# A change to a kernel

A Trainium2 kernel in Tile for eight cores. Each change is traced through the code before it is run; then its result is given, and at the end why.

## The inputs

From the reference program:

~~~python
D_MODEL = 1024
BATCH = 1
SEQ = 512
DEPTH = 1
CHUNK = 64
NORM_EPS = 1e-6
GDN_HEADS = 4
GDN_DK = 64
GDN_DV = 64
GDN_CONV = 4
DIFF_HEADS = 4
DIFF_DV = 64
DIFF_DQK = DIFF_DV // 2
Q_BLOCK = 128
SGU_GROUPS = 4
SGU_DG = 64
SGU_LEN = 128
SWA_HEADS = 4
SWA_KV_HEADS = 2
SWA_DH = 64
WINDOW = 128
WIN_CHUNKS = WINDOW // CHUNK
N_EXPERTS = 16
N_EXPERT_GROUPS = 4
EXPERTS_PER_GROUP = N_EXPERTS // N_EXPERT_GROUPS
TOP_K = 2
D_EXPERT = 512
GDN_W = GDN_HEADS * GDN_DV
DIFF_W = DIFF_HEADS * DIFF_DV
SGU_W = SGU_GROUPS * SGU_DG
SWA_W = SWA_HEADS * SWA_DH
SWA_KV_W = SWA_KV_HEADS * SWA_DH
D_MIX = GDN_W + DIFF_W + SGU_W + SWA_W
GDN_QKV = 2 * GDN_HEADS * GDN_DK + GDN_W
DIFF_QK = DIFF_HEADS * 2 * DIFF_DQK
SPLIT_SIZES = (GDN_QKV, GDN_W, GDN_HEADS, GDN_HEADS, DIFF_QK, DIFF_QK, DIFF_W, 2 * SGU_W, SWA_W, SWA_KV_W, SWA_KV_W)
D_IN = sum(SPLIT_SIZES)
kernel_name = "hybrid_parallel_heads_moe_encoder"
~~~

The reference program's inputs, by name, type and shape, before any split over the cores:

~~~text
x: bfloat16 [1, 512, 1024]
c: bfloat16 [1, 1024]
norm1: bfloat16 [1, 1024]
norm2: bfloat16 [1, 1024]
w_ada: bfloat16 [1, 1024, 6144]
b_ada: bfloat16 [1, 6144]
w_in: bfloat16 [1, 1024, 2824]
b_in: bfloat16 [1, 2824]
w_out: bfloat16 [1, 1024, 1024]
b_out: bfloat16 [1, 1024]
conv_w: bfloat16 [1, 4, 768]
a_log: bfloat16 [1, 4]
dt_bias: bfloat16 [1, 4]
gdn_norm: bfloat16 [1, 64]
lam_q1: bfloat16 [1, 32]
lam_k1: bfloat16 [1, 32]
lam_q2: bfloat16 [1, 32]
lam_k2: bfloat16 [1, 32]
diff_norm: bfloat16 [1, 64]
sgu_norm: bfloat16 [1, 4, 64]
sgu_w: bfloat16 [1, 4, 128, 128]
sgu_b: bfloat16 [1, 4, 128]
sinks: bfloat16 [1, 4]
router_w: bfloat16 [1024, 16]
router_b: bfloat16 [16]
w_gate: bfloat16 [1, 16, 1024, 512]
w_up: bfloat16 [1, 16, 1024, 512]
w_down: bfloat16 [1, 16, 512, 1024]
final_norm: bfloat16 [1024]
~~~

## The kernel

This version passes the check below. Parts that the changes do not touch are left out, as marked.

~~~python
import numpy as np
import ml_dtypes
import concourse.bass as bass
import concourse.tile as tile
from concourse import mybir
F = mybir.dt.float32
B = mybir.dt.bfloat16
ALU = mybir.AluOpType
AF = mybir.ActivationFunctionType
AX = mybir.AxisListType
RG = [list(range(8))]
EPS = 1e-6
NEG = -1.0e30
DBG = None
def dbg(name, ap):
    if DBG is not None:
        DBG(name, ap)
def input_shard_spec():
    r = ("core_a", "core_b", "hbm")
    return {
        "c": (None, r),
        "w_ada": (None, r, None),
        "w_gate": (None, r, None, None),
        "w_up": (None, r, None, None),
        "w_down": (None, r, None, None),
    }
def _common_consts():
    i = np.arange(128)
    a, b = i[:, None], i[None, :]
    same = lambda n: (a // n) == (b // n)
    tabs = [
        a == b,
        (a <= b) & same(64),
        same(64),
        (a < b) & same(64),
        same(16),
        same(32) & ~same(16),
        same(64) & ~same(32),
        (a // 32 == b // 32) & (a % 16 == b % 16),
        ((b // 16) % 2 == 0) & (a == a),
        ((b // 16) % 2 == 1) & (a == a),
    ]
    return np.concatenate([t.astype(np.float32) for t in tabs], axis=1)
def _core_consts():
    out = np.zeros((8, 128, 768), np.float32)
    p = np.arange(128)[:, None].astype(np.float64)
    for r in range(8):
# ... lines 48 to 58 left out
        out[r, :, 512:] = bw
    return out
def kernel(tc, ins, outs):
    nc = tc.nc
    V, S, G, T, Q = nc.vector, nc.scalar, nc.gpsimd, nc.tensor, nc.sync
    out = outs[0]
    pid = nc.partition_id()
    why = "derived from the core index, which is in range(8)"
    def rng(v, n):
        return nc.s_assert_within(v, 0, n, skip_runtime_bounds_check_because=why)
    h = rng(pid >> 1, 3)
    par = rng(pid & 1, 1)
    ctab = nc.inline_tensor(_common_consts().astype(ml_dtypes.bfloat16), name="ctab")
    ktab = nc.inline_tensor(_core_consts().reshape(8 * 128, 768), name="ktab")
    dtab = nc.inline_tensor(
        np.broadcast_to(np.concatenate([16.0 - np.arange(16), 4.0 - np.arange(4)])[None], (128, 20)).astype(np.float32),
        name="dtab")
    import contextlib
    with contextlib.ExitStack() as st:
        P0 = st.enter_context(tc.sbuf_pool(name="p0", bufs=1))
        def t0(shape, dt, name):
            return P0.tile(shape, dt, name=name)
        cT = t0([128, 1], B, "cT")
        Q.dma_start(out=cT[:], in_=ins["c"][0, :].rearrange("(p o) -> p o", o=1))
        wada = t0([128, 6144], B, "wada")
        wa = ins["w_ada"][0]
        Q.dma_start(out=wada[:, 0:2048], in_=wa[:, 0:2048])
        cb = t0([128, 10 * 128], B, "cb")
        S.dma_start(out=cb[:, 0:128], in_=ctab[:, 0:128])
        xt = t0([128, 4, 1024], B, "xt")
        xv = ins["x"][0].rearrange("(t p) d -> p t d", p=128)
        for t in range(4):
            (S if t % 2 == 0 else Q).dma_start(out=xt[:, t, :], in_=xv[:, t, :])
        vec = t0([72, 128], B, "vec")
        G.dma_start(out=vec[0:48, :], in_=ins["b_ada"][0].rearrange("(r p) -> r p", p=128))
        G.dma_start(out=vec[48:56, :], in_=ins["norm1"][0].rearrange("(r p) -> r p", p=128))
        W = t0([128, 8, 392], B, "W")
        wv = ins["w_in"][0].rearrange("(k p) c -> p k c", p=128)
        h2 = rng(pid >> 2, 1)
        par_kv = par * (64 * h2 - 64 * h)
        segs = [
            (256 + 64 * h) + par * (1032 - 256),
            (512 + 64 * h) + par * (2312 - 512),
            (0 + 64 * h) + par * (1288 - 0),
            (768 + 64 * h) + par * (2568 - 768) + par_kv,
            (1800 + 64 * h) + par * (1544 - 1800),
            (2056 + 64 * h) + par * (2696 - 2056) + par_kv,
        ]
        segs = [rng(v, 2824 - 64) for v in segs]
        for s in range(6):
            (Q if s % 2 == 0 else S).dma_start(out=W[:, :, s * 64:(s + 1) * 64], in_=wv[:, :, bass.ds(segs[s], 64)])
        wab = ins["w_in"][0][:, 1024:1032].rearrange("(k p) (two four) -> p k two four", p=128, two=2)
        for j in range(2):
            G.dma_start(out=W[:, :, 384 + j:385 + j], in_=wab[:, :, j, bass.ds(h, 1)])
        vh = t0([16, 128], B, "vh")
        G.memset(vh[:], 0.0)
        cw = ins["conv_w"][0]
        G.dma_start(out=vh[0:4, 0:64], in_=cw[:, bass.ds(256 + 64 * h, 64)])
        G.dma_start(out=vh[0:4, 64:128], in_=cw[:, bass.ds(512 + 64 * h, 64)])
        G.dma_start(out=vh[4:8, 0:64], in_=cw[:, bass.ds(64 * h, 64)])
        for s in range(6):
            G.dma_start(out=vh[8 + s // 2:9 + s // 2, (s % 2) * 64:(s % 2) * 64 + 64], in_=ins["b_in"][0:1, bass.ds(segs[s], 64)])
        G.dma_start(out=vh[11:12, 0:64], in_=ins["gdn_norm"][0:1, :])
        G.dma_start(out=vh[11:12, 64:128], in_=ins["sgu_norm"][0, bass.ds(h, 1), :])
        G.dma_start(out=vh[12:13, 0:64], in_=ins["diff_norm"][0:1, :])
        G.dma_start(out=cb[:, 128:], in_=ctab[:, 128:])
        bc1 = t0([128, 5], B, "bc1")
        bab = ins["b_in"][:, 1024:1032].rearrange("o (two four) -> o two four", two=2)
        G.dma_start(out=bc1[:, 0:1], in_=ins["a_log"][0:1, bass.ds(h, 1)].to_broadcast([128, 1]))
        G.dma_start(out=bc1[:, 1:2], in_=ins["dt_bias"][0:1, bass.ds(h, 1)].to_broadcast([128, 1]))
        G.dma_start(out=bc1[:, 2:3], in_=ins["sinks"][0:1, bass.ds(h, 1)].to_broadcast([128, 1]))
        G.dma_start(out=bc1[:, 3:4], in_=bab[:, 0, bass.ds(h, 1)].to_broadcast([128, 1]))
        G.dma_start(out=bc1[:, 4:5], in_=bab[:, 1, bass.ds(h, 1)].to_broadcast([128, 1]))
        lamv = t0([128, 4, 32], B, "lamv")
        for i, n in enumerate(["lam_q1", "lam_k1", "lam_q2", "lam_k2"]):
            G.dma_start(out=lamv[:, i, :], in_=ins[n][0:1, :].to_broadcast([128, 32]))
        sgw = t0([128, 128], B, "sgw")
        G.dma_start(out=sgw[:], in_=ins["sgu_w"][0, bass.ds(h, 1), :, :].rearrange("o i j -> (o i) j"))
        sgb = t0([64, 128], B, "sgb")
        G.dma_start(out=sgb[:], in_=ins["sgu_b"][0, bass.ds(h, 1), :].to_broadcast([64, 128]))
        kt = t0([128, 768], F, "kt")
        Q.dma_start(out=kt[:], in_=ktab[bass.ds(pid * 128, 128), :])
        Q.dma_start(out=wada[:, 2048:], in_=wa[:, 2048:])
        G.dma_start(out=vec[56:64, :], in_=ins["norm2"][0].rearrange("(r p) -> r p", p=128))
        G.dma_start(out=vec[64:72, :], in_=ins["b_out"][0].rearrange("(r p) -> r p", p=128))
        xo = t0([64, 1024], B, "xo")
        G.dma_start(out=xo[:], in_=ins["x"][0, bass.ds(pid * 64, 64), :])
        rw = t0([128, 8, 16], B, "rw")
        G.dma_start(out=rw[:], in_=ins["router_w"].rearrange("(k p) e -> p k e", p=128))
        rb = t0([64, 16], B, "rb")
        G.dma_start(out=rb[:], in_=ins["router_b"].rearrange("(o e) -> o e", o=1).to_broadcast([64, 16]))
        dt_ = t0([128, 20], F, "dt_")
        G.dma_start(out=dt_[:], in_=dtab[:, :])
        fn = t0([128, 512], B, "fn")
        fnv = ins["final_norm"].rearrange("(ch o c) -> ch o c", ch=2, o=1)
        for j in range(4):
            for ch in range(2):
                q0 = j * 32 + ch * 16
                G.dma_start(out=fn[q0:q0 + 16, :], in_=fnv[ch].to_broadcast([16, 512]))
        wout = t0([128, 4, 2, 1024], B, "wout")
        wo = ins["w_out"][0].rearrange("(two par h p) c -> two p h par c", two=2, par=2, h=4)
        for two in range(2):
            for pp in range(2):
                Q.dma_start(out=wout[two * 64:(two + 1) * 64, :, pp, :], in_=wo[two][:, :, pp, :])
        wg = t0([128, 2, 8, 512], B, "wg")
        wu = t0([128, 2, 8, 512], B, "wu")
        wd = t0([128, 2, 4, 1024], B, "wd")
        for e in range(2):
            Q.dma_start(out=wg[:, e], in_=ins["w_gate"][0, e].rearrange("(k p) f -> p k f", p=128))
            Q.dma_start(out=wu[:, e], in_=ins["w_up"][0, e].rearrange("(k p) f -> p k f", p=128))
        for e in range(2):
            Q.dma_start(out=wd[:, e], in_=ins["w_down"][0, e].rearrange("(m p) c -> p m c", p=128))
        identb = cb[:, 0:128]
        cf = t0([128, 10 * 128], F, "cf")
        G.tensor_copy(cf[:, 0:128], cb[:, 0:128])
        G.tensor_copy(cf[:, 128:], cb[:, 128:])
        ident, tri, blk64, strict, bd16, e32, e64, pairM, ch0, ch1 = [cf[:, i * 128:(i + 1) * 128] for i in range(10)]
        ones = t0([128, 128], F, "ones")
        G.memset(ones[:], 1.0)
        epst = t0([128, 1], F, "epst")
        G.memset(epst[:], EPS)
        one1 = t0([128, 1], F, "one1")
        G.memset(one1[:], 1.0)
        mod = t0([128, 48], F, "mod")
        rstd4 = t0([128, 4], F, "rstd4")
        om = t0([128, 8, 2, 64], B, "om")
        with contextlib.ExitStack() as st1:
            P1 = st1.enter_context(tc.sbuf_pool(name="p1", bufs=1))
            PW = st1.enter_context(tc.psum_pool(name="pw", bufs=7))
            PS = st1.enter_context(tc.psum_pool(name="ps", bufs=1))
            def pw(shape=(128, 512), dt=F, name="w"):
                return PW.tile(list(shape), dt, name=name, tag="w")
            def t1(shape, dt, name):
                return P1.tile(shape, dt, name=name)
            small = PS.tile([128, 512], F, name="small")
# ... lines 194 to 203 left out
            V.tensor_copy(snd1[:], pa[:, 0:32])
            with tc.collective(replica_groups=RG, shared_outs=[rec1[:]], sems=1) as cc:
                (rs,) = cc.sems
                inc = cc.remote_dma_broadcast_einops(rec1[:], snd1[:], remote_sem=rs, repeat="R p f -> S p R f")
                cc.wait_inc(rs, inc, acquire=[rec1[:]])
            vps = pw((128, 512), B, name="vps")
            T.transpose(vps[:, 0:72], vec[:], identb[0:72, 0:72])
            vecT = t1([128, 72], F, "vecT")
            V.tensor_copy(vecT[:, 0:56], vps[:, 0:56])
            T.transpose(vps[:, 80:96], vh[:], identb[0:16, 0:16])
            vhT = t1([128, 16], F, "vhT")
            V.tensor_copy(vhT[:], vps[:, 80:96])
            ssq = t1([128, 4], F, "ssq")
            junk = t1([128, 1024], F, "junk")
            for t in range(4):
                S.activation(junk[:], xt[:, t, :], AF.Square, accum_out=ssq[:, t:t + 1])
            nc.scalar.preload_act_table_set("natural_log_exp_and_others")
            lnr = t1([128, 4], F, "lnr")
            S.activation(lnr[:], ssq[:], AF.Ln, scale=1.0 / 1024, bias=epst[:])
            S.activation(rstd4[:], lnr[:], AF.Exp, scale=-0.5)
            dg = t1([128, 4, 128], F, "dg")
            for t in range(4):
                V.tensor_scalar(dg[:, t, :], ident, rstd4[:, t:t + 1], None, ALU.mult)
# ... lines 227 to 249 left out
            for k in range(8):
                S.activation(Whi[:, k, 0:386], W[:, k, 0:386], AF.Copy, scale=A1[:, k:k + 1])
                V.scalar_tensor_tensor(Wlo[:, k, 0:386], W[:, k, 0:386], A1[:, k:k + 1], Whi[:, k, 0:386], ALU.mult, ALU.subtract)
            pZ = [pw(name=f"pz{i}") for i in range(3)]
            for k in range(8):
                for i in (2, 0, 1):
                    for src in (Whi, Wlo):
                        T.matmul(pZ[i][:], src[:, k, i * 128:(i + 1) * 128], xT[:, k, :],
                                 start=(k == 0 and src is Whi), stop=(k == 7 and src is Wlo))
            for i in range(3):
                for k in range(8):
                    T.matmul(small[:, 2 * i:2 * i + 2], W[:, k, i * 128:(i + 1) * 128], s1[:, k, :], start=(k == 0), stop=(k == 7))
            for k in range(8):
                for j in range(2):
                    T.matmul(small[:, 8:10], s1[:, k, j:j + 1].to_broadcast([128, 128]), W[:, k, 384:386],
                             start=(k == 0 and j == 0), stop=(k == 7 and j == 1))
            for t in range(4):
                for k in range(8):
                    for src in (Whi, Wlo):
                        T.matmul(small[:, 16 + 2 * t:18 + 2 * t], xT[:, k, t * 128:(t + 1) * 128], src[:, k, 384:386],
                                 start=(k == 0 and src is Whi), stop=(k == 7 and src is Wlo))
            cst = t1([128, 4], F, "cst")
            V.tensor_reduce(cst[:, 0:3], small[:, 0:6].rearrange("p (i two) -> p i two", two=2), AX.X, ALU.add)
            V.tensor_tensor(cst[:, 0:3], cst[:, 0:3], vhT[:, 8:11], ALU.add)
            with tc.If(par == 0) as cmp:
                _even(tc, nc, locals())
            with cmp.Else():
                _odd(tc, nc, locals())
            snd2 = t1([128, 64], F, "snd2")
            rec2 = t1([128, 8, 64], F, "rec2")
            pa2 = pw(name="pa2")
            for m in range(32):
                T.matmul(pa2[:, 2 * m:2 * m + 2], wada[:, 2048 + m * 128:2048 + (m + 1) * 128], chl[:], start=True, stop=True)
            V.tensor_copy(snd2[:], pa2[:, 0:64])
            with tc.collective(replica_groups=RG, shared_outs=[rec2[:]], sems=1) as cc:
                (rs,) = cc.sems
                inc = cc.remote_dma_broadcast_einops(rec2[:], snd2[:], remote_sem=rs, repeat="R p f -> S p R f")
                cc.wait_inc(rs, inc, acquire=[rec2[:]])
            vps2 = pw((128, 512), B, name="vps2")
            T.transpose(vps2[:, 0:72], vec[:], identb[0:72, 0:72])
            vecU = t0([128, 72], F, "vecU")
            V.tensor_copy(vecU[:], vps2[:, 0:72])
            V.tensor_reduce(mod[:, 16:48], rec2[:].rearrange("p r (m two) -> p m r two", two=2), AX.XY, ALU.add)
            V.tensor_tensor(mod[:, 16:48], mod[:, 16:48], vecU[:, 16:48], ALU.add)
        dbg("mod", mod[:])
        dbg("om", om[:])
        _tail(tc, nc, locals())
def _split(nc, om, r0, src):
    V, S = nc.vector, nc.scalar
    sv = src.rearrange("p (s t) -> p s t", s=8)
    S.copy(om[r0:r0 + 64, :, 0, :], sv)
    V.tensor_tensor(om[r0:r0 + 64, :, 1, :], sv, om[r0:r0 + 64, :, 0, :], ALU.subtract)
def _even(tc, nc, L):
    V, S, G, T = nc.vector, nc.scalar, nc.gpsimd, nc.tensor
    pw, pZ, rbc, cst, small, vhT, bc1 = (L[n] for n in ("pw", "pZ", "rbc", "cst", "small", "vhT", "bc1"))
    ident, identb, tri, blk64, strict, bd16, e32, e64 = (L[n] for n in ("ident", "identb", "tri", "blk64", "strict", "bd16", "e32", "e64"))
    epst, om, rstd4 = L["epst"], L["om"], L["rstd4"]
    with tc.sbuf_pool(name="pe", bufs=1) as PE_:
        slots = {}
# ... lines 309 to 312 left out
        def t(shape, name, dt=F):
            return PE_.tile(list(shape), dt, name=name, tag=slots.get(name, name))
# ... lines 315 to 338 left out
        sg = t((64, 512), "sg")
# ... lines 340 to 343 left out
        nps = pw()
        T.matmul(nps[:], blk64, sqt[:], start=True, stop=True)
        zab = t((128, 4, 2), "zab")
        cab = t((128, 2), "cab")
        V.tensor_tensor(cab[:], small[:, 8:10], bc1[:, 3:5], ALU.add)
        V.tensor_tensor(zab[:], small[:, 16:24].rearrange("p (t j) -> p t j", j=2), rstd4[:].unsqueeze(2).to_broadcast([128, 4, 2]), ALU.mult)
        V.tensor_tensor(zab[:], zab[:], cab[:].unsqueeze(1).to_broadcast([128, 4, 2]), ALU.add)
        aa = t((128, 4), "aa")
        V.tensor_scalar(aa[:], zab[:, :, 0], bc1[:, 1:2], None, ALU.add)
        nab = t((128, 4), "nab")
        V.scalar_tensor_tensor(nab[:], aa[:], -1.0, aa[:], ALU.mult, ALU.min)
        nc.scalar.preload_act_table_set("natural_log_exp_and_others")
        rn = t((128, 512), "rn")
        S.activation(rn[:], nps[:], AF.Ln, bias=epst[:])
        S.activation(rn[:], rn[:], AF.Exp, scale=-0.5)
        sp = t((128, 4), "sp")
# ... lines 360 to 390 left out
        DT = t((128, 512), "DT")
# ... lines 392 to 394 left out
        MS = t((128, 512), "MS")
        G.tensor_tensor(v4(MS[:]), v4(DT[:]), bc4(strict), ALU.mult)
        MI = t((128, 512), "MI")
# ... lines 398 to 405 left out
        KK = pw()
        for i in range(4):
            T.matmul(KK[:, i * 128:(i + 1) * 128], kv[0:64, i * 128:(i + 1) * 128], kv[0:64, i * 128:(i + 1) * 128], start=True, stop=True)
        KQ = pw()
        for i in range(4):
            T.matmul(KQ[:, i * 128:(i + 1) * 128], kv[0:64, i * 128:(i + 1) * 128], q[:, i * 128:(i + 1) * 128], start=True, stop=True)
        NT = t((128, 512), "NT")
# ... lines 413 to 415 left out
        AT = t((128, 512), "AT")
# ... lines 417 to 419 left out
        R = t((128, 4, 128), "R")
# ... lines 421 to 425 left out
        V.tensor_tensor(ktl[:], tkv[:, :, 0:64], b64(et[:]), ALU.mult)
        def mm4(lhsT, rhs, name):
            ps = pw(name=name)
            for i in range(4):
                s_ = slice(i * 128, (i + 1) * 128)
                T.matmul(ps[:, s_], lhsT[:, s_], rhs[:, s_], start=True, stop=True)
            return ps
        def tr4(src, name):
            ps = pw(name=name)
            for i in range(4):
                s_ = slice(i * 128, (i + 1) * 128)
                T.transpose(ps[:, s_], src[:, s_], ident)
            return ps
        def sb(ps, name, eng):
            o = t((128, 512), name)
            if eng is S:
                S.copy(o[:], ps[:])
            else:
                eng.tensor_copy(o[:], ps[:])
            return o
        def addp(ps, y, name):
            o = t((128, 512), name)
            V.tensor_tensor(o[:], ps[:], y[:], ALU.add)
            return o
        BT = t((128, 512), "BT")
        G.tensor_tensor(v4(BT[:]), v4(NT[:]), bc4(bd16), ALU.mult)
        ET = t((128, 512), "ET")
# ... lines 453 to 469 left out
        Z = sb(mm4(E3, Y4, "zz"), "Z", V)
# ... lines 471 to 474 left out
        UW = addp(mm4(Y5, V1, "u1"), UW0, "UW")
# ... lines 476 to 512 left out
        orr = t((64, 512), "orr")
        S.activation(orr[:], ops_[0:64, :], AF.Ln, scale=1.0 / 64, bias=epst[0:64, :])
        S.activation(orr[:], orr[:], AF.Exp, scale=-0.5)
        oF = t((64, 512), "oF")
        V.tensor_tensor(oF[:], po[0:64, :], orr[:], ALU.mult)
        V.scalar_tensor_tensor(oF[:], oF[:], vhT[0:64, 11:12], sg[:], ALU.mult, ALU.mult)
        dbg("oF", oF[:])
        _split(nc, om, 0, oF[:])
        gt = pw(name="gt")
        for i in range(4):
# ... lines 523 to 538 left out
        for i in range(4):
            T.matmul(mx[0:64, i * 128:(i + 1) * 128], vs[:, i, :], wT[:], start=True, stop=True)
        oc = t((64, 512), "oc")
        sgn = t((64, 1), "sgn")
        V.tensor_copy(sgn[:], vhT[64:128, 11:12])
        V.scalar_tensor_tensor(v4(oc[:]), v4(mx[0:64, :]), sgn[:], L["sgb"][:].unsqueeze(1).to_broadcast([64, 4, 128]), ALU.mult, ALU.add)
        G.tensor_tensor(oc[:], oc[:], g2[0:64, :], ALU.mult)
        dbg("oc", oc[:])
        _split(nc, om, 64, oc[:])
def _odd(tc, nc, L):
    V, S, G, T = nc.vector, nc.scalar, nc.gpsimd, nc.tensor
    pw, pZ, rbc, cst, vhT, bc1, kt = (L[n] for n in ("pw", "pZ", "rbc", "cst", "vhT", "bc1", "kt"))
    ident, blk64, epst, om, lamv = (L[n] for n in ("ident", "blk64", "epst", "om", "lamv"))
    with tc.sbuf_pool(name="po", bufs=1) as PO, tc.sbuf_pool(name="pob", bufs=3) as POB:
        def t(shape, name, dt=F):
            return PO.tile(list(shape), dt, name=name)
# ... lines 555 to 565 left out
        VV = t((128, 4, 128), "VV")
# ... lines 567 to 580 left out
        for i in (3, 2, 1, 0):
# ... lines 582 to 584 left out
            for m in range(2):
                ps = pw(name="sc")
                T.matmul(ps[:, 0:n], zq[32 * m:32 * m + 32, qs], zk[32 * m:32 * m + 32, 0:n], start=True, stop=True)
                s_ = POB.tile([128, 512], F, name=f"s{m}")
                V.scalar_tensor_tensor(s_[:, 0:n], ps[:, 0:n], 32 ** -0.5, kt[:, 512 - n:512], ALU.mult, ALU.add)
                nm = POB.tile([128, 1], F, name=f"nm{m}")
                V.tensor_reduce(nm[:], s_[:, 0:n], AX.X, ALU.max, negate=True)
                sm = POB.tile([128, 1], F, name=f"sm{m}")
# ... lines 593 to 602 left out
            pT = POB.tile([128, 512], F, name="pT")
# ... lines 604 to 610 left out
            s_ = POB.tile([128, 256], F, name="sws")
            V.scalar_tensor_tensor(s_[:, 0:n2], ps[:, 0:n2], 0.125, kt[:, 768 - n2:768], ALU.mult, ALU.add)
            nm = POB.tile([128, 1], F, name="nmw")
            V.tensor_reduce(nm[:], s_[:, 0:n2], AX.X, ALU.max)
            V.tensor_scalar(nm[:], nm[:], snk[:], -1.0, ALU.max, ALU.mult)
            sm = POB.tile([128, 2], F, name="smw")
# ... lines 617 to 624 left out
            pT = POB.tile([128, 256], F, name="pTw")
# ... lines 626 to 630 left out
        ops_ = pw(name="dops")
        T.matmul(ops_[0:64, :], blk64[0:64, 0:64], osq[:], start=True, stop=True)
        nc.scalar.preload_act_table_set("natural_log_exp_and_others")
        orr = t((64, 512), "dorr")
        S.activation(orr[:], ops_[0:64, :], AF.Ln, scale=1.0 / 64, bias=epst[0:64, :])
        S.activation(orr[:], orr[:], AF.Exp, scale=-0.5)
        dn = t((64, 1), "dn")
        V.tensor_scalar(dn[:], vhT[0:64, 12:13], 0.8, None, ALU.mult)
        oF = t((64, 512), "doF")
        V.scalar_tensor_tensor(oF[:], pod[0:64, :], dn[:], orr[:], ALU.mult, ALU.mult)
        _split(nc, om, 0, oF[:])
        oW = t((64, 512), "oW")
        V.tensor_copy(oW[:], pow_[0:64, :])
        _split(nc, om, 64, oW[:])
def _tail(tc, nc, L):
    import contextlib
    V, S, G, T, Q = nc.vector, nc.scalar, nc.gpsimd, nc.tensor, nc.sync
    om, mod, vecU, ident, identb, ones, epst, xo = (L[n] for n in ("om", "mod", "vecU", "ident", "identb", "ones", "epst", "xo"))
    wout, wg, wu, wd, rw, rb, dt_, fn, pairM, ch0, ch1 = (L[n] for n in ("wout", "wg", "wu", "wd", "rw", "rb", "dt_", "fn", "pairM", "ch0", "ch1"))
    out = L["out"]
    with contextlib.ExitStack() as st:
        P2 = st.enter_context(tc.sbuf_pool(name="p2", bufs=1))
        PW = st.enter_context(tc.psum_pool(name="pw2", bufs=7))
        PSm = st.enter_context(tc.psum_pool(name="psm2", bufs=1))
        def t(shape, name, dt=F):
            return P2.tile(list(shape), dt, name=name)
        def pw(shape=(128, 512), dt=F, name="w"):
            return PW.tile(list(shape), dt, name=name, tag="w")
# ... lines 659 to 692 left out
        for k in range(8):
            T.matmul(rp[:, 0:64], ones[:], sq[:, k, :], start=(k == 0), stop=(k == 7))
        r2 = t((128, 64), "r2")
        nc.scalar.preload_act_table_set("natural_log_exp_and_others")
        S.activation(r2[:], rp[:, 0:64], AF.Ln, scale=1.0 / 1024, bias=epst[:])
        S.activation(r2[:], r2[:], AF.Exp, scale=-0.5)
        hx = t((128, 8, 64), "hx")
        V.tensor_tensor(hx[:], x1[:], r2[:].unsqueeze(1).to_broadcast([128, 8, 64]), ALU.mult)
        V.tensor_tensor(hx[:], hx[:], bk(A2[:]), ALU.mult)
        V.tensor_tensor(hx[:], hx[:], bk(mod[:, 24:32]), ALU.add)
# ... lines 703 to 730 left out
        V.tensor_tensor(gs[:], gs[:], lo[:, :, 1], ALU.max)
        def onehot(src, n, desc, name):
            m = t((64, 1), name + "m")
            V.tensor_reduce(m[:], src, AX.X, ALU.max)
            w = t((64, n), name + "w")
            V.scalar_tensor_tensor(w[:], src, m[:], desc, ALU.is_equal, ALU.mult)
            V.tensor_reduce(m[:], w[:], AX.X, ALU.max)
            V.tensor_scalar(w[:], w[:], m[:], None, ALU.is_equal)
            return w
# ... lines 740 to 771 left out
        for kk in range(4):
            T.matmul(g2p[:, kk * 128:(kk + 1) * 128], ch0, dgs[:, kk, :], start=True, stop=False)
            T.matmul(g2p[:, kk * 128:(kk + 1) * 128], ch1, dgs[:, 4 + kk, :], start=False, stop=True)
        g2f = t((128, 512), "g2f")
        S.copy(g2f[:], g2p[:])
        ypt = t((128, 4, 1024), "ypt", B)
        hTv = hT[:].rearrange("p r (k t) -> p r k t", k=8)
        for e in range(2):
            he = t((128, 4, 512), f"he{e}", B)
            for m in range(4):
# ... lines 782 to 787 left out
                sg = P2.tile([128, 512], F, name="sgx", bufs=2)
# ... lines 789 to 820 left out
        pf = pw(name="pf")
        T.matmul(pf[:, 0:1], pairM, fs[:], start=True, stop=True)
        fr = t((128, 1), "fr")
        nc.scalar.preload_act_table_set("natural_log_exp_and_others")
        S.activation(fr[:], pf[:, 0:1], AF.Ln, scale=1.0 / 1024, bias=epst[:])
        S.activation(fr[:], fr[:], AF.Exp, scale=-0.5)
        of = t((128, 512), "of", B)
# ... lines 828 to 839 left out
~~~

## The check

Each version is built for the chip and then run in the instruction-level simulator with its race detector on. The run must end, and the outputs must be finite and agree with the reference within bounds. A version can fail by a data race, a semaphore race, a deadlock, NaN or inf, wrong values, a read of memory that it has not written, or a refusal by the build. The simulator fills memory that was never written with NaN and refuses most reads of bytes that still belong to an earlier tile. Tile gives a tile its slot at its first write; tiles of one tag take their slots in the order in which the code first writes them, while other ready work may be reordered; a deadlock over slots is found when the kernel is built.

## Change 1, to the kernel above

~~~diff
--- before.py
+++ after.py
@@ -12,17 +12,26 @@
 EPS = 1e-6
 NEG = -1.0e30
 DBG = None
+def _preln(tc, nc):
+    return lambda: tc.keep_in_program_order(nc.scalar.preload_act_table_set("natural_log_exp_and_others"))
 def dbg(name, ap):
     if DBG is not None:
         DBG(name, ap)
 def input_shard_spec():
     r = ("core_a", "core_b", "hbm")
+    q = ("core_a", "core_b")
     return {
         "c": (None, r),
         "w_ada": (None, r, None),
         "w_gate": (None, r, None, None),
         "w_up": (None, r, None, None),
         "w_down": (None, r, None, None),
+        "a_log": (None, q),
+        "dt_bias": (None, q),
+        "sinks": (None, q),
+        "sgu_norm": (None, q, None),
+        "sgu_w": (None, q, None, None),
+        "sgu_b": (None, q, None),
     }
 def _common_consts():
     i = np.arange(128)
@@ -61,6 +70,7 @@
 def kernel(tc, ins, outs):
     nc = tc.nc
     V, S, G, T, Q = nc.vector, nc.scalar, nc.gpsimd, nc.tensor, nc.sync
+    preln = _preln(tc, nc)
     out = outs[0]
     pid = nc.partition_id()
     why = "derived from the core index, which is in range(8)"
@@ -78,22 +88,6 @@
         P0 = st.enter_context(tc.sbuf_pool(name="p0", bufs=1))
         def t0(shape, dt, name):
             return P0.tile(shape, dt, name=name)
-        cT = t0([128, 1], B, "cT")
-        Q.dma_start(out=cT[:], in_=ins["c"][0, :].rearrange("(p o) -> p o", o=1))
-        wada = t0([128, 6144], B, "wada")
-        wa = ins["w_ada"][0]
-        Q.dma_start(out=wada[:, 0:2048], in_=wa[:, 0:2048])
-        cb = t0([128, 10 * 128], B, "cb")
-        S.dma_start(out=cb[:, 0:128], in_=ctab[:, 0:128])
-        xt = t0([128, 4, 1024], B, "xt")
-        xv = ins["x"][0].rearrange("(t p) d -> p t d", p=128)
-        for t in range(4):
-            (S if t % 2 == 0 else Q).dma_start(out=xt[:, t, :], in_=xv[:, t, :])
-        vec = t0([72, 128], B, "vec")
-        G.dma_start(out=vec[0:48, :], in_=ins["b_ada"][0].rearrange("(r p) -> r p", p=128))
-        G.dma_start(out=vec[48:56, :], in_=ins["norm1"][0].rearrange("(r p) -> r p", p=128))
-        W = t0([128, 8, 392], B, "W")
-        wv = ins["w_in"][0].rearrange("(k p) c -> p k c", p=128)
         h2 = rng(pid >> 2, 1)
         par_kv = par * (64 * h2 - 64 * h)
         segs = [
@@ -105,80 +99,96 @@
             (2056 + 64 * h) + par * (2696 - 2056) + par_kv,
         ]
         segs = [rng(v, 2824 - 64) for v in segs]
+        cT = t0([128, 1], B, "cT")
+        Q.dma_start(out=cT[:], in_=ins["c"][0, :].rearrange("(p o) -> p o", o=1))
+        wada = t0([128, 6144], B, "wada")
+        wa = ins["w_ada"][0]
+        Q.dma_start(out=wada[:, 0:2048], in_=wa[:, 0:2048])
+        cb = t0([128, 10 * 128], B, "cb")
+        S.dma_start(out=cb[:, 0:128], in_=ctab[:, 0:128])
+        xt = t0([128, 4, 1024], B, "xt")
+        xv = ins["x"][0].rearrange("(t p) d -> p t d", p=128)
+        vec = t0([72, 128], B, "vec")
+        G.dma_start(out=vec[0:48, :], in_=ins["b_ada"][0].rearrange("(r p) -> r p", p=128))
+        G.dma_start(out=vec[48:56, :], in_=ins["norm1"][0].rearrange("(r p) -> r p", p=128))
+        brow = t0([1, 2824], B, "brow")
+        G.dma_start(out=brow[:], in_=ins["b_in"][0:1, :])
+        cwr = t0([4, 768], B, "cwr")
+        G.dma_start(out=cwr[:], in_=ins["conv_w"][0])
+        for t in range(4):
+            (S if t % 2 == 0 else Q).dma_start(out=xt[:, t, :], in_=xv[:, t, :])
+        cT_ = cT
+        W = t0([128, 8, 392], B, "W")
+        wv = ins["w_in"][0].rearrange("(k p) c -> p k c", p=128)
+        for s in (4, 5, 0, 1, 2, 3):
+            Q.dma_start(out=W[:, :, s * 64:(s + 1) * 64], in_=wv[:, :, bass.ds(segs[s], 64)])
+        wab = t0([128, 8, 8], B, "wab")
+        G.dma_start(out=wab[:], in_=ins["w_in"][0][:, 1024:1032].rearrange("(k p) c -> p k c", p=128))
+        S.dma_start(out=cb[:, 128:], in_=ctab[:, 128:])
+        Q.dma_start(out=wada[:, 2048:], in_=wa[:, 2048:])
+        G.tensor_copy(W[:, :, 384], wab[:, :, bass.ds(h, 1)].rearrange("p k o -> p (k o)"))
+        G.tensor_copy(W[:, :, 385], wab[:, :, bass.ds(h + 4, 1)].rearrange("p k o -> p (k o)"))
+        bsel = t0([1, 392], B, "bsel")
         for s in range(6):
-            (Q if s % 2 == 0 else S).dma_start(out=W[:, :, s * 64:(s + 1) * 64], in_=wv[:, :, bass.ds(segs[s], 64)])
-        wab = ins["w_in"][0][:, 1024:1032].rearrange("(k p) (two four) -> p k two four", p=128, two=2)
+            G.tensor_copy(bsel[:, s * 64:(s + 1) * 64], brow[:, bass.ds(segs[s], 64)])
         for j in range(2):
-            G.dma_start(out=W[:, :, 384 + j:385 + j], in_=wab[:, :, j, bass.ds(h, 1)])
-        vh = t0([16, 128], B, "vh")
-        G.memset(vh[:], 0.0)
-        cw = ins["conv_w"][0]
-        G.dma_start(out=vh[0:4, 0:64], in_=cw[:, bass.ds(256 + 64 * h, 64)])
-        G.dma_start(out=vh[0:4, 64:128], in_=cw[:, bass.ds(512 + 64 * h, 64)])
-        G.dma_start(out=vh[4:8, 0:64], in_=cw[:, bass.ds(64 * h, 64)])
-        for s in range(6):
-            G.dma_start(out=vh[8 + s // 2:9 + s // 2, (s % 2) * 64:(s % 2) * 64 + 64], in_=ins["b_in"][0:1, bass.ds(segs[s], 64)])
-        G.dma_start(out=vh[11:12, 0:64], in_=ins["gdn_norm"][0:1, :])
-        G.dma_start(out=vh[11:12, 64:128], in_=ins["sgu_norm"][0, bass.ds(h, 1), :])
-        G.dma_start(out=vh[12:13, 0:64], in_=ins["diff_norm"][0:1, :])
-        G.dma_start(out=cb[:, 128:], in_=ctab[:, 128:])
-        bc1 = t0([128, 5], B, "bc1")
-        bab = ins["b_in"][:, 1024:1032].rearrange("o (two four) -> o two four", two=2)
-        G.dma_start(out=bc1[:, 0:1], in_=ins["a_log"][0:1, bass.ds(h, 1)].to_broadcast([128, 1]))
-        G.dma_start(out=bc1[:, 1:2], in_=ins["dt_bias"][0:1, bass.ds(h, 1)].to_broadcast([128, 1]))
-        G.dma_start(out=bc1[:, 2:3], in_=ins["sinks"][0:1, bass.ds(h, 1)].to_broadcast([128, 1]))
-        G.dma_start(out=bc1[:, 3:4], in_=bab[:, 0, bass.ds(h, 1)].to_broadcast([128, 1]))
-        G.dma_start(out=bc1[:, 4:5], in_=bab[:, 1, bass.ds(h, 1)].to_broadcast([128, 1]))
+            G.tensor_copy(bsel[:, 384 + j:385 + j], brow[:, bass.ds(1024 + 4 * j + h, 1)])
+        vh = t0([4, 192], B, "vh")
+        for j, o in enumerate((256, 512, 0)):
+            G.tensor_copy(vh[:, j * 64:(j + 1) * 64], cwr[:, bass.ds(o + 64 * h, 64)])
+        identb = cb[:, 0:128]
+        cf = t0([128, 10 * 128], F, "cf")
+        ident, tri, blk64, strict, bd16, e32, e64, pairM, ch0, ch1 = [cf[:, i * 128:(i + 1) * 128] for i in range(10)]
+        ones = t0([128, 128], F, "ones")
+        V.memset(ones[:], 1.0)
+        onesb = t0([1, 128], B, "onesb")
+        V.memset(onesb[:], 1.0)
+        epst = t0([128, 1], F, "epst")
+        V.memset(epst[:], EPS)
+        one1 = t0([128, 1], F, "one1")
+        V.memset(one1[:], 1.0)
+        bc1 = t0([128, 3], B, "bc1")
         lamv = t0([128, 4, 32], B, "lamv")
-        for i, n in enumerate(["lam_q1", "lam_k1", "lam_q2", "lam_k2"]):
-            G.dma_start(out=lamv[:, i, :], in_=ins[n][0:1, :].to_broadcast([128, 32]))
         sgw = t0([128, 128], B, "sgw")
-        G.dma_start(out=sgw[:], in_=ins["sgu_w"][0, bass.ds(h, 1), :, :].rearrange("o i j -> (o i) j"))
         sgb = t0([64, 128], B, "sgb")
-        G.dma_start(out=sgb[:], in_=ins["sgu_b"][0, bass.ds(h, 1), :].to_broadcast([64, 128]))
+        vn = t0([2, 128], B, "vn")
         kt = t0([128, 768], F, "kt")
-        Q.dma_start(out=kt[:], in_=ktab[bass.ds(pid * 128, 128), :])
-        Q.dma_start(out=wada[:, 2048:], in_=wa[:, 2048:])
-        G.dma_start(out=vec[56:64, :], in_=ins["norm2"][0].rearrange("(r p) -> r p", p=128))
-        G.dma_start(out=vec[64:72, :], in_=ins["b_out"][0].rearrange("(r p) -> r p", p=128))
         xo = t0([64, 1024], B, "xo")
-        G.dma_start(out=xo[:], in_=ins["x"][0, bass.ds(pid * 64, 64), :])
         rw = t0([128, 8, 16], B, "rw")
-        G.dma_start(out=rw[:], in_=ins["router_w"].rearrange("(k p) e -> p k e", p=128))
         rb = t0([64, 16], B, "rb")
-        G.dma_start(out=rb[:], in_=ins["router_b"].rearrange("(o e) -> o e", o=1).to_broadcast([64, 16]))
         dt_ = t0([128, 20], F, "dt_")
-        G.dma_start(out=dt_[:], in_=dtab[:, :])
-        fn = t0([128, 512], B, "fn")
-        fnv = ins["final_norm"].rearrange("(ch o c) -> ch o c", ch=2, o=1)
-        for j in range(4):
-            for ch in range(2):
-                q0 = j * 32 + ch * 16
-                G.dma_start(out=fn[q0:q0 + 16, :], in_=fnv[ch].to_broadcast([16, 512]))
+        fnr = t0([1, 1024], B, "fnr")
         wout = t0([128, 4, 2, 1024], B, "wout")
-        wo = ins["w_out"][0].rearrange("(two par h p) c -> two p h par c", two=2, par=2, h=4)
-        for two in range(2):
-            for pp in range(2):
-                Q.dma_start(out=wout[two * 64:(two + 1) * 64, :, pp, :], in_=wo[two][:, :, pp, :])
         wg = t0([128, 2, 8, 512], B, "wg")
         wu = t0([128, 2, 8, 512], B, "wu")
         wd = t0([128, 2, 4, 1024], B, "wd")
-        for e in range(2):
-            Q.dma_start(out=wg[:, e], in_=ins["w_gate"][0, e].rearrange("(k p) f -> p k f", p=128))
-            Q.dma_start(out=wu[:, e], in_=ins["w_up"][0, e].rearrange("(k p) f -> p k f", p=128))
-        for e in range(2):
-            Q.dma_start(out=wd[:, e], in_=ins["w_down"][0, e].rearrange("(m p) c -> p m c", p=128))
-        identb = cb[:, 0:128]
-        cf = t0([128, 10 * 128], F, "cf")
-        G.tensor_copy(cf[:, 0:128], cb[:, 0:128])
-        G.tensor_copy(cf[:, 128:], cb[:, 128:])
-        ident, tri, blk64, strict, bd16, e32, e64, pairM, ch0, ch1 = [cf[:, i * 128:(i + 1) * 128] for i in range(10)]
-        ones = t0([128, 128], F, "ones")
-        G.memset(ones[:], 1.0)
-        epst = t0([128, 1], F, "epst")
-        G.memset(epst[:], EPS)
-        one1 = t0([128, 1], F, "one1")
-        G.memset(one1[:], 1.0)
+        def late_loads():
+            for i, n in enumerate(("a_log", "dt_bias", "sinks")):
+                G.dma_start(out=bc1[:, i:i + 1], in_=ins[n][0:1, :].to_broadcast([128, 1]))
+            G.dma_start(out=vn[0:1, 0:64], in_=ins["gdn_norm"][0:1, :])
+            G.dma_start(out=vn[0:1, 64:128], in_=ins["sgu_norm"][0])
+            G.dma_start(out=vn[1:2, 0:64], in_=ins["diff_norm"][0:1, :])
+            Q.dma_start(out=kt[:], in_=ktab[bass.ds(pid * 128, 128), :])
+            for i, n in enumerate(["lam_q1", "lam_k1", "lam_q2", "lam_k2"]):
+                G.dma_start(out=lamv[:, i, :], in_=ins[n][0:1, :].to_broadcast([128, 32]))
+            G.dma_start(out=sgw[:], in_=ins["sgu_w"][0, 0])
+            G.dma_start(out=sgb[:], in_=ins["sgu_b"][0].to_broadcast([64, 128]))
+            G.dma_start(out=vec[56:64, :], in_=ins["norm2"][0].rearrange("(r p) -> r p", p=128))
+            G.dma_start(out=vec[64:72, :], in_=ins["b_out"][0].rearrange("(r p) -> r p", p=128))
+            G.dma_start(out=xo[:], in_=ins["x"][0, bass.ds(pid * 64, 64), :])
+            G.dma_start(out=rw[:], in_=ins["router_w"].rearrange("(k p) e -> p k e", p=128))
+            G.dma_start(out=rb[:], in_=ins["router_b"].rearrange("(o e) -> o e", o=1).to_broadcast([64, 16]))
+            G.dma_start(out=dt_[:], in_=dtab[:, :])
+            G.dma_start(out=fnr[:], in_=ins["final_norm"].rearrange("(o c) -> o c", o=1))
+            wo = ins["w_out"][0].rearrange("(two par h p) c -> two p h par c", two=2, par=2, h=4)
+            for two in range(2):
+                for pp in range(2):
+                    Q.dma_start(out=wout[two * 64:(two + 1) * 64, :, pp, :], in_=wo[two][:, :, pp, :])
+            for e in range(2):
+                Q.dma_start(out=wg[:, e], in_=ins["w_gate"][0, e].rearrange("(k p) f -> p k f", p=128))
+                Q.dma_start(out=wu[:, e], in_=ins["w_up"][0, e].rearrange("(k p) f -> p k f", p=128))
+            for e in range(2):
+                Q.dma_start(out=wd[:, e], in_=ins["w_down"][0, e].rearrange("(m p) c -> p m c", p=128))
         mod = t0([128, 48], F, "mod")
         rstd4 = t0([128, 4], F, "rstd4")
         om = t0([128, 8, 2, 64], B, "om")
@@ -206,18 +216,23 @@
                 (rs,) = cc.sems
                 inc = cc.remote_dma_broadcast_einops(rec1[:], snd1[:], remote_sem=rs, repeat="R p f -> S p R f")
                 cc.wait_inc(rs, inc, acquire=[rec1[:]])
+            G.tensor_copy(cf[:, 0:128], cb[:, 0:128])
+            late_loads()
+            G.tensor_copy(cf[:, 128:], cb[:, 128:])
             vps = pw((128, 512), B, name="vps")
-            T.transpose(vps[:, 0:72], vec[:], identb[0:72, 0:72])
-            vecT = t1([128, 72], F, "vecT")
+            T.transpose(vps[:, 0:56], vec[0:56, :], identb[0:56, 0:56])
+            vecT = t1([128, 56], F, "vecT")
             V.tensor_copy(vecT[:, 0:56], vps[:, 0:56])
-            T.transpose(vps[:, 80:96], vh[:], identb[0:16, 0:16])
-            vhT = t1([128, 16], F, "vhT")
-            V.tensor_copy(vhT[:], vps[:, 80:96])
+            vhT = t1([128, 12], F, "vhT")
+            T.transpose(vps[:, 80:84], vh[:, 0:128], identb[0:4, 0:4])
+            T.transpose(vps[0:64, 84:88], vh[:, 128:192], identb[0:4, 0:4])
+            V.tensor_copy(vhT[:, 0:4], vps[:, 80:84])
+            V.tensor_copy(vhT[0:64, 4:8], vps[0:64, 84:88])
             ssq = t1([128, 4], F, "ssq")
             junk = t1([128, 1024], F, "junk")
             for t in range(4):
                 S.activation(junk[:], xt[:, t, :], AF.Square, accum_out=ssq[:, t:t + 1])
-            nc.scalar.preload_act_table_set("natural_log_exp_and_others")
+            preln()
             lnr = t1([128, 4], F, "lnr")
             S.activation(lnr[:], ssq[:], AF.Ln, scale=1.0 / 1024, bias=epst[:])
             S.activation(rstd4[:], lnr[:], AF.Exp, scale=-0.5)
@@ -251,30 +266,30 @@
                 S.activation(Whi[:, k, 0:386], W[:, k, 0:386], AF.Copy, scale=A1[:, k:k + 1])
                 V.scalar_tensor_tensor(Wlo[:, k, 0:386], W[:, k, 0:386], A1[:, k:k + 1], Whi[:, k, 0:386], ALU.mult, ALU.subtract)
             pZ = [pw(name=f"pz{i}") for i in range(3)]
-            for k in range(8):
-                for i in (2, 0, 1):
+            for i in (2, 0, 1):
+                for k in range(8):
                     for src in (Whi, Wlo):
                         T.matmul(pZ[i][:], src[:, k, i * 128:(i + 1) * 128], xT[:, k, :],
                                  start=(k == 0 and src is Whi), stop=(k == 7 and src is Wlo))
-            for i in range(3):
-                for k in range(8):
-                    T.matmul(small[:, 2 * i:2 * i + 2], W[:, k, i * 128:(i + 1) * 128], s1[:, k, :], start=(k == 0), stop=(k == 7))
-            for k in range(8):
-                for j in range(2):
-                    T.matmul(small[:, 8:10], s1[:, k, j:j + 1].to_broadcast([128, 128]), W[:, k, 384:386],
-                             start=(k == 0 and j == 0), stop=(k == 7 and j == 1))
-            for t in range(4):
-                for k in range(8):
-                    for src in (Whi, Wlo):
-                        T.matmul(small[:, 16 + 2 * t:18 + 2 * t], xT[:, k, t * 128:(t + 1) * 128], src[:, k, 384:386],
-                                 start=(k == 0 and src is Whi), stop=(k == 7 and src is Wlo))
+                if i == 2:
+                    for ii in (2, 0, 1):
+                        for k in range(8):
+                            T.matmul(small[:, 2 * ii:2 * ii + 2], W[:, k, ii * 128:(ii + 1) * 128], s1[:, k, :],
+                                     start=(ii == 2 and k == 0), stop=False, skip_group_check=True)
+                        T.matmul(small[:, 2 * ii:2 * ii + 1], bsel[:, ii * 128:(ii + 1) * 128], onesb[:, 0:1],
+                                 start=False, stop=True, skip_group_check=True)
+                    for k in range(8):
+                        for j in range(2):
+                            T.matmul(small[:, 8:10], s1[:, k, j:j + 1].to_broadcast([128, 128]), W[:, k, 384:386],
+                                     start=False, stop=False, skip_group_check=True)
+                    T.matmul(small[:, 8:10], onesb[:], bsel[:, 384:386], start=False, stop=True, skip_group_check=True)
+                    for t in range(4):
+                        for k in range(8):
+                            for src in (Whi, Wlo):
+                                T.matmul(small[:, 16 + 2 * t:18 + 2 * t], xT[:, k, t * 128:(t + 1) * 128], src[:, k, 384:386],
+                                         start=False, stop=(k == 7 and src is Wlo), skip_group_check=True)
             cst = t1([128, 4], F, "cst")
             V.tensor_reduce(cst[:, 0:3], small[:, 0:6].rearrange("p (i two) -> p i two", two=2), AX.X, ALU.add)
-            V.tensor_tensor(cst[:, 0:3], cst[:, 0:3], vhT[:, 8:11], ALU.add)
-            with tc.If(par == 0) as cmp:
-                _even(tc, nc, locals())
-            with cmp.Else():
-                _odd(tc, nc, locals())
             snd2 = t1([128, 64], F, "snd2")
             rec2 = t1([128, 8, 64], F, "rec2")
             pa2 = pw(name="pa2")
@@ -289,8 +304,14 @@
             T.transpose(vps2[:, 0:72], vec[:], identb[0:72, 0:72])
             vecU = t0([128, 72], F, "vecU")
             V.tensor_copy(vecU[:], vps2[:, 0:72])
+            T.transpose(vps2[:, 80:82], vn[:], identb[0:2, 0:2])
+            V.tensor_copy(vhT[:, 8:10], vps2[:, 80:82])
             V.tensor_reduce(mod[:, 16:48], rec2[:].rearrange("p r (m two) -> p m r two", two=2), AX.XY, ALU.add)
             V.tensor_tensor(mod[:, 16:48], mod[:, 16:48], vecU[:, 16:48], ALU.add)
+            with tc.If(par == 0) as cmp:
+                _even(tc, nc, locals())
+            with cmp.Else():
+                _odd(tc, nc, locals())
         dbg("mod", mod[:])
         dbg("om", om[:])
         _tail(tc, nc, locals())
@@ -301,6 +322,7 @@
     V.tensor_tensor(om[r0:r0 + 64, :, 1, :], sv, om[r0:r0 + 64, :, 0, :], ALU.subtract)
 def _even(tc, nc, L):
     V, S, G, T = nc.vector, nc.scalar, nc.gpsimd, nc.tensor
+    preln = _preln(tc, nc)
     pw, pZ, rbc, cst, small, vhT, bc1 = (L[n] for n in ("pw", "pZ", "rbc", "cst", "small", "vhT", "bc1"))
     ident, identb, tri, blk64, strict, bd16, e32, e64 = (L[n] for n in ("ident", "identb", "tri", "blk64", "strict", "bd16", "e32", "e64"))
     epst, om, rstd4 = L["epst"], L["om"], L["rstd4"]
@@ -345,14 +367,14 @@
         T.matmul(nps[:], blk64, sqt[:], start=True, stop=True)
         zab = t((128, 4, 2), "zab")
         cab = t((128, 2), "cab")
-        V.tensor_tensor(cab[:], small[:, 8:10], bc1[:, 3:5], ALU.add)
+        V.tensor_copy(cab[:], small[:, 8:10])
         V.tensor_tensor(zab[:], small[:, 16:24].rearrange("p (t j) -> p t j", j=2), rstd4[:].unsqueeze(2).to_broadcast([128, 4, 2]), ALU.mult)
         V.tensor_tensor(zab[:], zab[:], cab[:].unsqueeze(1).to_broadcast([128, 4, 2]), ALU.add)
         aa = t((128, 4), "aa")
         V.tensor_scalar(aa[:], zab[:, :, 0], bc1[:, 1:2], None, ALU.add)
         nab = t((128, 4), "nab")
         V.scalar_tensor_tensor(nab[:], aa[:], -1.0, aa[:], ALU.mult, ALU.min)
-        nc.scalar.preload_act_table_set("natural_log_exp_and_others")
+        preln()
         rn = t((128, 512), "rn")
         S.activation(rn[:], nps[:], AF.Ln, bias=epst[:])
         S.activation(rn[:], rn[:], AF.Exp, scale=-0.5)
@@ -515,7 +537,7 @@
         S.activation(orr[:], orr[:], AF.Exp, scale=-0.5)
         oF = t((64, 512), "oF")
         V.tensor_tensor(oF[:], po[0:64, :], orr[:], ALU.mult)
-        V.scalar_tensor_tensor(oF[:], oF[:], vhT[0:64, 11:12], sg[:], ALU.mult, ALU.mult)
+        V.scalar_tensor_tensor(oF[:], oF[:], vhT[0:64, 8:9], sg[:], ALU.mult, ALU.mult)
         dbg("oF", oF[:])
         _split(nc, om, 0, oF[:])
         gt = pw(name="gt")
@@ -540,13 +562,14 @@
             T.matmul(mx[0:64, i * 128:(i + 1) * 128], vs[:, i, :], wT[:], start=True, stop=True)
         oc = t((64, 512), "oc")
         sgn = t((64, 1), "sgn")
-        V.tensor_copy(sgn[:], vhT[64:128, 11:12])
+        V.tensor_copy(sgn[:], vhT[64:128, 8:9])
         V.scalar_tensor_tensor(v4(oc[:]), v4(mx[0:64, :]), sgn[:], L["sgb"][:].unsqueeze(1).to_broadcast([64, 4, 128]), ALU.mult, ALU.add)
         G.tensor_tensor(oc[:], oc[:], g2[0:64, :], ALU.mult)
         dbg("oc", oc[:])
         _split(nc, om, 64, oc[:])
 def _odd(tc, nc, L):
     V, S, G, T = nc.vector, nc.scalar, nc.gpsimd, nc.tensor
+    preln = _preln(tc, nc)
     pw, pZ, rbc, cst, vhT, bc1, kt = (L[n] for n in ("pw", "pZ", "rbc", "cst", "vhT", "bc1", "kt"))
     ident, blk64, epst, om, lamv = (L[n] for n in ("ident", "blk64", "epst", "om", "lamv"))
     with tc.sbuf_pool(name="po", bufs=1) as PO, tc.sbuf_pool(name="pob", bufs=3) as POB:
@@ -630,12 +653,12 @@
         S.activation(osq[:], pod[0:64, :], AF.Square)
         ops_ = pw(name="dops")
         T.matmul(ops_[0:64, :], blk64[0:64, 0:64], osq[:], start=True, stop=True)
-        nc.scalar.preload_act_table_set("natural_log_exp_and_others")
+        preln()
         orr = t((64, 512), "dorr")
         S.activation(orr[:], ops_[0:64, :], AF.Ln, scale=1.0 / 64, bias=epst[0:64, :])
         S.activation(orr[:], orr[:], AF.Exp, scale=-0.5)
         dn = t((64, 1), "dn")
-        V.tensor_scalar(dn[:], vhT[0:64, 12:13], 0.8, None, ALU.mult)
+        V.tensor_scalar(dn[:], vhT[0:64, 9:10], 0.8, None, ALU.mult)
         oF = t((64, 512), "doF")
         V.scalar_tensor_tensor(oF[:], pod[0:64, :], dn[:], orr[:], ALU.mult, ALU.mult)
         _split(nc, om, 0, oF[:])
@@ -645,8 +668,9 @@
 def _tail(tc, nc, L):
     import contextlib
     V, S, G, T, Q = nc.vector, nc.scalar, nc.gpsimd, nc.tensor, nc.sync
+    preln = _preln(tc, nc)
     om, mod, vecU, ident, identb, ones, epst, xo = (L[n] for n in ("om", "mod", "vecU", "ident", "identb", "ones", "epst", "xo"))
-    wout, wg, wu, wd, rw, rb, dt_, fn, pairM, ch0, ch1 = (L[n] for n in ("wout", "wg", "wu", "wd", "rw", "rb", "dt_", "fn", "pairM", "ch0", "ch1"))
+    wout, wg, wu, wd, rw, rb, dt_, fnr, pairM, ch0, ch1 = (L[n] for n in ("wout", "wg", "wu", "wd", "rw", "rb", "dt_", "fnr", "pairM", "ch0", "ch1"))
     out = L["out"]
     with contextlib.ExitStack() as st:
         P2 = st.enter_context(tc.sbuf_pool(name="p2", bufs=1))
@@ -693,7 +717,7 @@
         for k in range(8):
             T.matmul(rp[:, 0:64], ones[:], sq[:, k, :], start=(k == 0), stop=(k == 7))
         r2 = t((128, 64), "r2")
-        nc.scalar.preload_act_table_set("natural_log_exp_and_others")
+        preln()
         S.activation(r2[:], rp[:, 0:64], AF.Ln, scale=1.0 / 1024, bias=epst[:])
         S.activation(r2[:], r2[:], AF.Exp, scale=-0.5)
         hx = t((128, 8, 64), "hx")
@@ -774,6 +798,11 @@
             T.matmul(g2p[:, kk * 128:(kk + 1) * 128], ch1, dgs[:, 4 + kk, :], start=False, stop=True)
         g2f = t((128, 512), "g2f")
         S.copy(g2f[:], g2p[:])
+        fnp = pw(name="fnp")
+        for i, m in enumerate((8, 9)):
+            T.matmul(fnp[:], L["cb"][0:1, m * 128:(m + 1) * 128], fnr[:, i * 512:(i + 1) * 512], start=(i == 0), stop=(i == 1))
+        fn = t((128, 512), "fn")
+        S.copy(fn[:], fnp[:])
         ypt = t((128, 4, 1024), "ypt", B)
         hTv = hT[:].rearrange("p r (k t) -> p r k t", k=8)
         for e in range(2):
@@ -821,7 +850,7 @@
         pf = pw(name="pf")
         T.matmul(pf[:, 0:1], pairM, fs[:], start=True, stop=True)
         fr = t((128, 1), "fr")
-        nc.scalar.preload_act_table_set("natural_log_exp_and_others")
+        preln()
         S.activation(fr[:], pf[:, 0:1], AF.Ln, scale=1.0 / 1024, bias=epst[:])
         S.activation(fr[:], fr[:], AF.Exp, scale=-0.5)
         of = t((128, 512), "of", B)
~~~

### Trace

1. Hunks in order.
 - `_preln` wraps the table preload in `keep_in_program_order`; every preload site changes to `preln()`.
 - `input_shard_spec` adds six head-indexed inputs over `("core_a","core_b")`.
 - The front loads are reordered. New tiles are `brow [1,2824]`, `cwr [4,768]`, `wab [128,8,8]`, `bsel [1,392]`, `onesb [1,128]`, `vn [2,128]` and `fnr [1,1024]`. `vh` shrinks to `[4,192]` and loses its memset, and `bc1` shrinks to 3 columns.
 - `late_loads()` runs after the first collective.
 - The `vps` transposes become 56, 4 and 4 wide; `vecT` is `[128,56]` and `vhT` is `[128,12]`.
 - Projection loops become i-outer. All groups in bank `small` share one `start`, and the bias rows enter by matmul.
 - The second collective moves ahead of the `If`. A transpose of `vn` fills `vhT[:, 8:10]`.
 - Readers of `vhT` columns 11 and 12 move to 8 and 9, and `cab` becomes a copy.
 - The tail builds `fn` by two one-row matmuls through `fnp`, pool tag "w".

2. Sharding. Does each core still get its own head? `h = pid >> 1` takes 4 values. If the core index is `core_a, core_b, hbm` from high bit to low, two axes give `pid >> 1`. The shapes then are `a_log [1,1]`, `sgu_norm [1,1,64]`, `sgu_w [1,1,128,128]` and `sgu_b [1,1,128]`. `ins["sgu_w"][0, 0]` is 128×128, and `ins["sgu_b"][0]` is `[1,128]`, broadcastable to 64 rows. The existing three-axis tuple splits 16 experts into 2 per core, so the scheme agrees as far as it is printed.

3. Bias selection. D_IN is 768+256+4+4+256+256+256+512+256+128+128 = 2824, so `brow` fits exactly. Segment starts are bounded by 2760, and 2760+64 = 2824. The last scalar read is 1024+4+3 = 1031. `bsel` covers s=0 (0:64), s=3 (192:256), s=5 (320:384), then columns 384 and 385. Columns 386:392 stay unwritten. Readers take `ii*128:(ii+1)*128` for ii up to 2 (ending at 384) and `384:386`, so the unwritten six are never read.

4. `W` and `wab`. `wab` is written whole by one DMA. `h` indexes 0..3 and `h + 4` indexes 4..7 of 8, matching the old `two four` view. `W` columns 384 and 385 come from GpSimd copies SBUF to SBUF, legal for that engine. `Whi` and `Wlo` read 0:386 only.

5. `vh`. Offsets 256, 512 and 0 plus 64h, length 64, end at most at 512+192+64 = 768, the width of `cwr`. Every byte of `vh [4,192]` is written by j=0,1,2. `T.transpose(vps[:, 80:84], vh[:, 0:128], ...)` yields the pair formerly in rows 0:4; the second yields 64 partitions for 84:88. Both are bf16 with even counts at even starts, so paired words are aligned. `vhT[64:128, 4:8]` is left unwritten, where it was zero. The reader of columns 4:8 is in left-out lines; the source is only 64 channels, but the read is not shown.

6. `vec`. The first transpose reads rows 0:56, written by two DMAs. Rows 56:72 are loaded in `late_loads`, traced before the `vps2` transpose of `vec[:]`, so the read depends on them. `cf` is likewise written after the first collective and before printed readers such as `dg`.

7. The shared `small` bank. Would clearing once suffice? The Trainium skill's PSUM page says `first_mm` clears bits over the whole 2 KiB bank in the written quadrants, while a matmul without it overwrites where the bit is clear and adds where set. First trip is ii=2, k=0 with `start` on columns 4:6, all 128 partitions. Then k=1..7 add, and the bias adds to column 4. For ii=0, k=0 columns 0:2 have clear bits and are overwritten, then accumulated; ii=1 uses 2:4. Columns 8:10 receive 16 products plus `onesb.T @ bsel[:,384:386]`. For t=3 columns 22:24 receive 16 products. The column sets are disjoint.
 The bias goes only into the first of each pair, and the reduction over `two` adds it once, which replaces the removed `vhT[:, 8:11]` add. `cab` already contains the two biases in 8:10. The sums agree.

8. Could another matmul be placed before the sole `start`? The `start` comes first in code and waits on `s1` and the first-loaded W segments (4, 5); the others in the bank need `s1` too, plus later data. No printed line forces an inversion.

9. Slots. `pa2` and `vps2` take tag "w" while three `pZ` are alive, in a pool of 7. Each is released after its copy, before the branch needs more. In the tail `fnp` is released after `S.copy(fn[:], fnp[:])`. No cycle is visible. The SBUF total cannot be formed because many tiles are in left-out lines; the visible growth is about 11 KiB in `p0`, which leaves some doubt.

10. `fn`. `cb[0:1, 1024:1152]` is row 0 of ch0, 1 where `(b//16)%2==0`, and 1152:1280 is ch1. Each is `[1,128]` stationary against `[1,512]` moving. Partition q gets half 0 if its sixteen-group is even, half 1 otherwise. The old loop placed `ch` at `j*32+ch*16`, the same map. `start` is at i=0 and `stop` at i=1.

11. `vn`. Who writes its two rows of 128? The writes are `vn[0:1, 0:64]` from gdn_norm, `vn[0:1, 64:128]` from sgu_norm and `vn[1:2, 0:64]` from diff_norm. Nothing writes `vn[1:2, 64:128]`. The old tile had `G.memset(vh[:], 0.0)`, which zeroed the counterpart `vh[12, 64:128]`; the diff deletes that line and adds none for `vn`. Is the gap read? `T.transpose(vps2[:, 80:82], vn[:], identb[0:2, 0:2])` takes both rows at full width, so it reads 64 bf16 elements of never-written SBUF. `vn` belongs to `p0`, the first pool, with one buffer, so no earlier tile's value lies there.

12. Consequences of that read. The Trainium skill's TensorE page describes a transpose as a matmul of the data with the identity. As sums of products, `vps2[64+j, 80]` = `vn[0,64+j]*1 + vn[1,64+j]*0`, and NaN times 0 is NaN. Then `vhT[64:128, 8:9]`, copied into `sgn`, spoils `oc`. If the mode moves data unchanged, only `vhT[64:128, 9]` is NaN, and `_odd` reads `vhT[0:64, 9:10]` only in the printed part. The read of unwritten bytes happens either way, on every core, before the `If`.

13. Weighing. The one certain fault is the read of `vn[1, 64:128]` by the transpose: no schedule supplies a writer. NaN further on is its result and comes later. Space and the unseen reader of `vhT` columns 4:8 are only possible. The forecast is that the run stops on the never-written read; next likely is a report of NaN.

Verdict before the run: it reads memory that it has not written, or goes out of bounds (chance of passing: 5 in 100).

### Result

The version produced NaN or inf.

~~~text
concourse.bass_interp.WorkerFailure: Worker process crashed during simulation: 1 (exit code 1), 2 (exit code 1), 3 (exit code 1), 4 (exit code 1), 5 (exit code 1), 6 (exit code 1), 7 (exit code 1), 8 (exit code 1)
Worker 1 raised bass_rust.NonfiniteError: vps2_553 has 64 nan elements, 25%
(The other workers' errors are in this exception's `raised`, and on stderr.)
~~~

## Trying a fix

Step 11 found it: the 64 NaN elements of `vps2_553` are the unwritten `vn[1:2, 64:128]`, and 25% is 64 of the 256 that the `vn` transpose writes. A zero fill of `vn` supplies them; `vhT[64:128, 4:8]`, step 5's similar gap, gets one too.

~~~diff
--- before.py
+++ after.py
@@ -153,4 +153,5 @@
         sgb = t0([64, 128], B, "sgb")
         vn = t0([2, 128], B, "vn")
+        V.memset(vn[:], 0.0)
         kt = t0([128, 768], F, "kt")
         xo = t0([64, 1024], B, "xo")
@@ -225,4 +226,5 @@
             V.tensor_copy(vecT[:, 0:56], vps[:, 0:56])
             vhT = t1([128, 12], F, "vhT")
+            V.memset(vhT[:], 0.0)
             T.transpose(vps[:, 80:84], vh[:, 0:128], identb[0:4, 0:4])
             T.transpose(vps[0:64, 84:88], vh[:, 128:192], identb[0:4, 0:4])
~~~

Both rows of `vn` are filled before the three loads overwrite their parts, so all 256 transposed elements are finite. Tile orders the loads after the fill. The patch adds two instructions and no space. The branches and the tail come after the stop, so a second fault in their left-out lines may have been hidden; that is the main doubt. Chance of passing: 85 in 100.

The patched version passed the check.

The run confirms that the fill of `vn` ends the NaN report; the patched version was not run on a chip. It removes the unwritten read, but no printed line uses the filled values, so as far as the printed code shows the fill of `vn` only quiets the check. The `vn` loads now wait for the fill. The fill could also stand at the head of `late_loads`. The `vhT` fill rests on a guess at left-out readers, and no run tested it alone.

## Why change 1 failed

The rule comes from the check's NaN fill and the message: a transpose's output must be finite over the whole extent that a later copy reads, used or not. Before the change, `G.memset(vh[:], 0.0)` kept it so.

On a chip the gap would hold leftover bytes that no printed line uses, so only the checker objects (not run).

The trace in hindsight. The cause was right, but the forecast named the wrong report. Step 11 decided it.

Step 13, "the run stops on the never-written read", is false: the report was NaN in the transpose's output.

Step 12's "As sums of products" branch is false. It would spoil columns 80 and 81, 128 elements, twice what was reported, so its other branch holds and `sgn` stays finite.

Step 8, "the others in the bank need `s1` too", is false: the bias matmuls read `bsel` and `onesb`, and columns 16:24 read `xT`, `Whi` and `Wlo`. The patched version keeps this.

Step 9, "about 11 KiB in `p0`", is false: net growth is 9756 bytes per partition before padding, about 9.5 KiB.

The patched version's pass settles the space and slot doubts of step 9. It leaves step 5's open, since the patch fills `vhT` as well. Steps 2, 5 and 9 touched left-out or unseen parts.

To carry over. When a change repacks small loads into a new tile and drops the old tile's memset, compare the written rectangles with the full extent that the transpose reads, even where no later line uses the gap.
